# A change to a kernel

A Trainium2 kernel in raw Bass. Each change is traced through the code before it is run; then its result is given, and at the end why.

## The inputs

From the reference program:

~~~python
D_MODEL = 1024
BATCH = 1
SEQ = 2048
DEPTH = 1
DEC_BATCH = 8
DEC_SEQ = 8
PAST_LEN = 16384
PAGE_SIZE = 128
MIX_WIDTH = D_MODEL
POOL_WIDTH = MIX_WIDTH // 2
SSM_WIDTH = MIX_WIDTH - POOL_WIDTH
POOL_WINDOWS = (2, 4, 8, 16)
N_POOL_GROUPS = len(POOL_WINDOWS)
POOL_GROUP = POOL_WIDTH // N_POOL_GROUPS
POOL_BUF = max(POOL_WINDOWS) - 1
SSM_GROUP = 16
N_SSM_GROUPS = SSM_WIDTH // SSM_GROUP
SSM_STATE = 64
DT_MIN = 1e-3
DT_MAX = 1e-1
N_EXPERT_GROUPS = 4
EXPERTS_PER_GROUP = 4
N_EXPERTS = N_EXPERT_GROUPS * EXPERTS_PER_GROUP
EXPERT_TOP_K = 2
EXPERT_HIDDEN = 256
N_MOD = 6
EPS = 1e-6
kernel_name = 'hybrid_pool_s5_hmoe_adaln_step'
~~~

The reference program's inputs, by name, type and shape:

~~~text
x_prompt: float32 [1, 2048, 1024]
x_sample: float32 [8, 8, 1024]
c_prompt: float32 [1, 1024]
c_sample: float32 [8, 1024]
state_pool: float32 [1, 8, 15, 512]
state_ssm_re: float32 [1, 8, 32, 64]
state_ssm_im: float32 [1, 8, 32, 64]
w_ada: float32 [1, 1024, 6144]
b_ada: float32 [1, 6144]
norm1_g: float32 [1, 1024]
w_in: float32 [1, 1024, 1024]
pool_w: float32 [1, 4, 128, 128]
pool_scale: float32 [1, 512]
ssm_a_re: float32 [1, 32, 64]
ssm_a_im: float32 [1, 32, 64]
ssm_log_dt: float32 [1, 32]
ssm_b_re: float32 [1, 32, 64, 16]
ssm_b_im: float32 [1, 32, 64, 16]
ssm_c_re: float32 [1, 32, 16, 64]
ssm_c_im: float32 [1, 32, 16, 64]
ssm_d: float32 [1, 32, 16]
glu_w: float32 [1, 512, 512]
glu_b: float32 [1, 512]
w_out: float32 [1, 1024, 1024]
norm2_g: float32 [1, 1024]
router_w1: float32 [1, 1024, 4]
router_b1: float32 [1, 4]
router_w2: float32 [1, 4, 1024, 4]
router_b2: float32 [1, 4, 4]
exp_w_gate: float32 [1, 16, 1024, 256]
exp_w_up: float32 [1, 16, 1024, 256]
exp_w_down: float32 [1, 16, 256, 1024]
final_norm_g: float32 [1024]
~~~

## The kernel

This version passes the check below. Parts that the changes do not touch are left out, as marked.

~~~python
from contextlib import ExitStack
import numpy as np
import concourse.bass as bass
from concourse import mybir
F32 = mybir.dt.float32
F32R = mybir.dt.float32r
I32 = mybir.dt.int32
ALU = mybir.AluOpType
ACT = mybir.ActivationFunctionType
AX_X = mybir.AxisListType.X
P = 128
D = 1024
# ... lines 13 to 19 left out
TOK = TP + TS
# ... lines 21 to 24 left out
STEP = 8
NCH = TOK // STEP
PCH = TP // STEP
LOG_CH = PCH.bit_length() - 1
G = 32
GH = 16
NS = 64
PAIRS = G // 2
# ... lines 33 to 179 left out
def in_projection(k, a, s1, w_hi, w_lo, xraw, xn, ss, A1, B1, u_pool, u_ssm):
    nc = k.nc
    k.stage = "in_projection"
    with ExitStack() as st:
# ... lines 184 to 200 left out
        with nc.Block() as block:
            @block.sync
            def _(sp):
                for u in range(2):
                    sp.sem_inc(ust_out[u], 16)
                def stores(b, w):
                    for m in range(KD):
# ... lines 208 to 212 left out
                        else:
                            c0 = NSEQ + b * (BLK // STEP) if w == BLK else 0
                            dst = u_ssm[(m - QH) * P:(m - QH + 1) * P, :, bass.ds(c0, w // STEP)]
                            sp.dma_start(dst, ust[:, m % 2, 0:w].rearrange("p (s c) -> p s c", s=STEP)
# ... lines 217 to 230 left out
                for m in range(QH):
                    sp.dma_start(u_ssm[m * P:(m + 1) * P, :, 0:NSEQ], ust[:, 1, m * TS:(m + 1) * TS]
                                 .rearrange("p (s c) -> p s c", s=STEP)).then_inc(ust_out[1], 16)
# ... lines 234 to 236 left out
            def _(act):
# ... lines 238 to 253 left out
                def evac(b, m, w):
                    act.wait_ge(mm_done, MM0 + 8 * b + m + 1)
                    act.wait_ge(ust_out[m % 2], 16 * (4 * b + m // 2) + 16)
                    if m < QH:
                        act.copy(ust[:, m % 2, 0:w], psM[:, m % 2, 0:w]).then_inc(u_evac, 1)
                    else:
                        act.copy(ust[:, m % 2, 0:w].rearrange("p (s c) -> p c s", s=STEP),
                                 psM[:, m % 2, 0:w].rearrange("p (c s) -> p c s", s=STEP)).then_inc(u_evac, 1)
                for t in range(KD):
                    modulate(0, t, first=True)
                with act.Fori(0, NBLK - 1) as b:
                    for m in range(KD):
                        evac(b, m, BLK)
# ... lines 267 to 270 left out
                for m in range(KD):
                    evac(NBLK - 1, m, BLK)
# ... lines 273 to 280 left out
                act.copy(ust[:, 1, 0:QH * TS].rearrange("p (m s c) -> p m s c", m=QH, s=STEP),
                         psT[:, 0, QH * TS:2 * QH * TS].rearrange("p (m c s) -> p m s c", m=QH, s=STEP)
# ... lines 283 to 287 left out
                    hi = hT_hi[:, par, t, 0:w] if isinstance(par, int) else \
                        hT_hi[:, bass.ds(par, 1), t, 0:w].rearrange("p a n -> p (a n)")
                    lo = hT_lo[:, par, t, 0:w] if isinstance(par, int) else \
                        hT_lo[:, bass.ds(par, 1), t, 0:w].rearrange("p a n -> p (a n)")
                    dve.tensor_copy(hi, hf[:, t % 2, 0:w]).then_inc(hi_done, 1)
                    dve.wait_ge(hi_done, 8 * b + t + 1)
                    dve.tensor_tensor(lo, hf[:, t % 2, 0:w], hi.bitcast(F32), ALU.subtract).then_inc(lo_done, 1)
                for t in range(KD):
                    split(0, t, BLK, 0)
                with dve.Fori(0, NBLK - 1) as b:
                    normalise(dve, s1, b + 1, P, TPB, xraw, xn, ss)
                    dve.wait_ge(mm_done, MM0 + 8 * b)
                    for t in range(KD):
                        split(b + 1, t, BLK, (b + 1) & 1)
                normalise(dve, s1, NBLK, TS, 1, xraw, xn, ss)
                dve.wait_ge(mm_done, MM0 + 8 * (NBLK - 1))
                for t in range(KD):
                    dve.wait_ge(t_done, 8 * NBLK + t + 1)
                    ps = psT[:, t % 2, 0:TS].rearrange("p (q s) -> p q s", s=LSEQ)
                    h = hf[:, t % 2, 0:TS].rearrange("p (q s) -> p q s", s=LSEQ)
                    dve.tensor_tensor(h, ps, A1[:, t, 1:ROWS].unsqueeze(2).broadcast_to([P, NSEQ, LSEQ]),
                                      ALU.mult).then_inc(s1["hs"], 1)
                    dve.wait_ge(s1["hs"], t + 1)
                    dve.tensor_tensor(h, h, B1[:, t, 1:ROWS].unsqueeze(2).broadcast_to([P, NSEQ, LSEQ]),
                                      ALU.add).then_inc(hf_done, 1)
                    split(NBLK, t, TS, NBLK % 2)
                dve.wait_ge(mm_done, MM0 + 8 * NBLK + 1)
                dve.tensor_copy(u_s[:, 1, :], psM[0:TS, 1, :]).then_inc(us_done, 1)
            @block.tensor
            def _(pe):
                pe.sem_inc(mm_done, MM0)
                def turn(b, t, rows, tiles, first=False):
                    if t == 0:
                        pe.wait_ge(xn_done, b + 1)
                    if not (first and t < 2):
                        pe.wait_ge(hf_done, 8 * b + t - 1)
                    for j in range(tiles):
                        mm = pe.transpose(psT[:, t % 2, j * P:j * P + rows], xn[0:rows, j, t * P:(t + 1) * P],
                                          k.ident[0:rows, 0:rows])
                    mm.then_inc(t_done, 1)
                def product(b, m, w, par):
                    if m == 0:
                        pe.wait_ge(lo_done, 8 * b + 8)
                    pe.wait_ge(u_evac, UE0 + 8 * b + m - 1)
                    for t in range(KD):
                        r = [x[:, par, t, 0:w] if isinstance(par, int) else
                             x[:, bass.ds(par, 1), t, 0:w].rearrange("p a n -> p (a n)") for x in (hT_hi, hT_lo)]
                        mm = matmul3(pe, psM[:, m % 2, 0:w], w_hi[:, t, m * P:(m + 1) * P],
                                     w_lo[:, t, m * P:(m + 1) * P], r[0], r[1], t == 0, t == KD - 1)
                    mm.then_inc(mm_done, 1)
                for t in range(KD):
                    turn(0, t, P, TPB, first=True)
                with pe.Fori(0, NBLK - 1) as b:
                    for m in range(KD):
                        product(b, m, BLK, b & 1)
                        for t in t_steps(m):
                            turn(b + 1, t, P, TPB)
                for m in range(KD):
                    product(NBLK - 1, m, BLK, (NBLK - 1) % 2)
                    for t in t_steps(m):
                        turn(NBLK, t, TS, 1)
                pe.wait_ge(lo_done, 8 * (NBLK + 1))
                pe.wait_ge(u_evac, UE0 + 8 * NBLK)
                for n in range(2):
                    c = slice(n * BLK, (n + 1) * BLK)
                    for t in range(KD):
                        mm = matmul3(pe, psM[0:TS, n, :], hT_hi[:, NBLK % 2, t, 0:TS], hT_lo[:, NBLK % 2, t, 0:TS],
                                     w_hi[:, t, c], w_lo[:, t, c], t == 0, t == KD - 1)
                mm.then_inc(mm_done, 1)
                pe.wait_ge(us_done, 2)
                for m in range(KD):
                    mm = pe.transpose(psT[:, 0, m * TS:(m + 1) * TS], u_s[:, m // QH, m % QH * P:(m % QH + 1) * P],
                                      k.ident[0:TS, 0:TS])
                mm.then_inc(mm_done, 1)
TWO_PI = 6.283185307179586
TWO_PI_HI = 6.28125
TWO_PI_MID = float(np.float32(TWO_PI - TWO_PI_HI))
TWO_PI_LO = TWO_PI - TWO_PI_HI - TWO_PI_MID
LN2 = 0.6931471805599453
LN2_HI = 0.693359375
LN2_LO = LN2 - LN2_HI
EXP_C = [1 / 5040, 1 / 720, 1 / 120, 1 / 24, 1 / 6, 1 / 2, 1.0]
ROUND = 12582912.0
ADA_W = 128
ADA_FIRST = 2 * D
ADA_N = (6 * D - ADA_FIRST) // ADA_W
ZP = BUF + TP
ZS = BUF + LSEQ
def mixers(k, a, o, mod_d, u_pool, u_ssm, mix_d, g_d):
    nc = k.nc
    k.stage = "mixers"
    with ExitStack() as st:
        U = k.sb(st, "U", [P, G, NCH])
        H = k.sb(st, "H", [P, 2, PAIRS, NCH + 1])
        scratch = k.sb(st, "scratch", [P, 2, 2, PAIRS * P])
        T = k.sb(st, "T", [P, G, P])
        VB = k.sb(st, "VB", [P, 2, PAIRS, P])
        CL = k.sb(st, "CL", [P, 2, PAIRS, (STEP + 1) * GH])
        raw = k.sb(st, "raw3", [P, 2, KD, ADA_W])
        brow = k.sb(st, "brow3", [1, 2, ADA_W])
        ones = k.sb(st, "ones3", [1, ROWS])
        modrow = k.sb(st, "modrow", [ROWS, 2, ADA_W])
        z = k.sb(st, "z", [P, 3, ZP])
        zs = k.sb(st, "zs", [P, QH, NSEQ, ZS])
        ws = k.sb(st, "ws", [P, 2, NSEQ, ZS])
        pooled_s = k.sb(st, "pooled_s", [P, TS])
        yst = k.sb(st, "yst", [P, 2, NCH])
        pst = k.sb(st, "pst", [P, 2, BLK])
        pw = k.sb(st, "pw", [P, QH, P])
        pscale = k.sb(st, "pscale", [P, QH])
        cnt_i = k.sb(st, "cnt_i", [P, 16], I32)
        cnt = k.sb(st, "cnt", [P, QH + 1, 16])
        B = k.sb(st, "B", [P, 2, PAIRS, GH])
        Bb = k.sb(st, "Bb", [P, 2, PAIRS, GH])
        C = k.sb(st, "C", [P, 2, PAIRS, GH])
        h0 = k.sb(st, "h0", [P, 2, NSEQ, PAIRS])
        fin_s = k.sb(st, "fin_s", [P, 2, NSEQ, PAIRS])
        PW = k.sb(st, "PW", [P, 2, STEP + 1, PAIRS])
        sm = k.sb(st, "sm", [P, 24, PAIRS])
        ph = B[:].rearrange("p a k h -> p (a k h)")[:, 0:(LOG_CH + 2) * 2 * PAIRS].rearrange(
            "p (j a k) -> p j a k", j=LOG_CH + 2, a=2)
        dskip = k.sb(st, "dskip", [GH, G])
        dd = yst[:].rearrange("p a c -> p (a c)")[0:GH, 0:G * GH].rearrange("h (g e) -> h g e", g=G)
        Hf = H[:].rearrange("p a b c -> p (a b c)")
        crow = Hf[0:GH, 0:2 * G * NS].rearrange("h (a n) -> h a n", a=2)
        o1 = 2 * G * NS
        arow = Hf[0:PAIRS, o1:o1 + 3 * P].rearrange("k (a n) -> k a n", a=3)
        dtrow = Hf[0:PAIRS, o1 + 3 * P:o1 + 3 * P + 4]
        o2 = o1 + 3 * P + 4
        h0row = Hf[:, o2:o2 + 2 * P].rearrange("p (a n) -> p a n", a=2)
        o3 = o2 + 2 * P
        sprow = Hf[0:NSEQ * BUF, o3:o3 + HALF]
        o4 = o3 + HALF
        nprow = Hf[0:TS, o4:o4 + 2 * HALF].rearrange("p (a n) -> p a n", a=2)
        o5 = o4 + 2 * HALF
        ztail = Hf[:, o5:o5 + QH * BUF].rearrange("p (q j) -> p q j", q=QH)
        o6 = o5 + QH * BUF
        zsrow = Hf[:, o6:o6 + QH * TS].rearrange("p (q j) -> p q j", q=QH)
        WB = scratch[:, 0].rearrange("p a (k n) -> p a k n", k=PAIRS)
        tmp = scratch[:, 1]
        KK = scratch[0:GH, 1].rearrange("h a n -> h (a n)").rearrange("h (g n) -> h g n", g=G)
        E = scratch[:].rearrange("p a b n -> p (a b n)").rearrange("p (a k c) -> p a k c", a=2, k=PAIRS)
        rt = VB[:].rearrange("p a k n -> p (a k n)").rearrange("p (t k c) -> p t k c", t=8, k=2)
        finrow = rt[:, 6].rearrange("p k (a n) -> p (k a) n", n=P)
        psA = k.ps(st, "psA3", [P, 2, BLK])
        psX = k.ps(st, "psX3", [P, 4, BLK])
        psP = k.ps(st, "psP3", [P, 2, BLK])
        names = ("tab_in", "c3_in", "h0_in", "sp_in", "pw_in", "u3_in", "zs_in", "z_in", "dt_row",
                 "x_fill", "x_evac", "ada2_mm", "a_evac", "arg", "sins", "wb_ready", "cl_ready",
                 "kk_diag", "t_zero", "t_in", "dve3", "pool3", "cnt_i_ok", "cnt_ok", "pooled", "p_mm", "p_evac",
                 "h_ready", "h_fix", "np_out", "fin_out", "b3_in", "d3_in", "ones_ok", "z_head", "zt_in")
        s = {n: k.sem(n) for n in names}
        raw_in = [k.sem(f"raw3_in{i}") for i in range(2)]
        mod_out = [k.sem(f"mod_out{i}") for i in range(2)]
# ... lines 442 to 448 stand in the diff
        with nc.Block() as block:
            @block.sync
            def _(sp):
                for i, n in enumerate(("ssm_a_re", "ssm_a_im")):
                    sp.dma_start(arow[:, i, :], a[n][0].rearrange("(k g) p -> k (g p)", g=2)).then_inc(s["tab_in"], 16)
                sp.dma_start(dtrow[:, 0:2], a["ssm_log_dt"][0].rearrange("(k g) -> k g", g=2)).then_inc(s["tab_in"], 16)
                for i, n in enumerate(("ssm_c_re", "ssm_c_im")):
                    sp.dma_start(crow[:, i, :].rearrange("h (g p) -> h g p", g=G),
                                 a[n][0].rearrange("g h p -> h g p")).then_inc(s["c3_in"], 16)
                for i, n in enumerate(("ssm_b_re", "ssm_b_im")):
                    sp.dma_start(B[:, i], a[n][0].rearrange("(k g) p h -> (g p) k h", g=2)).then_inc(s["b3_in"], 16)
                sp.dma_start(sprow, a["state_pool"][0].rearrange("b j c -> (b j) c")).then_inc(s["sp_in"], 16)
                for i, n in enumerate(("state_ssm_re", "state_ssm_im")):
                    sp.dma_start(h0row[:, i, :], a[n][0].rearrange("b (k g) p -> (b k) (g p)", g=2)
                                 ).then_inc(s["h0_in"], 16)
                for q in range(QH):
                    sp.dma_start(zs[:, q, :, BUF:ZS], u_pool[q * P:(q + 1) * P, TP:TOK]
                                 .rearrange("p (b j) -> p b j", b=NSEQ)).then_inc(s["zs_in"], 16)
                sp.dma_start(zsrow, u_pool[:, TP:TOK].rearrange("(q p) j -> p q j", p=P)).then_inc(s["zt_in"], 16)
                sp.dma_start(ztail, u_pool[:, TP - BUF:TP].rearrange("(q p) j -> p q j", p=P)).then_inc(s["zt_in"], 16)
                sp.dma_start(dskip[:], a["ssm_d"][0].rearrange("g h -> h g"),
                             allow_slow_non_contiguous=True).then_inc(s["d3_in"], 16)
                sp.dma_start(pw[:], a["pool_w"][0].rearrange("q c d -> c q d")).then_inc(s["pw_in"], 16)
                sp.dma_start(pscale[:], a["pool_scale"][0].rearrange("(q p) -> p q", p=P),
                             allow_slow_non_contiguous=True).then_inc(s["pw_in"], 16)
                sp.dma_start(o["pool_s"][0, :, 0:BUF - LSEQ, :], a["state_pool"][0, :, LSEQ:BUF, :]).then_inc(s["np_out"], 16)
                ada = a["w_ada"][0].rearrange("(k p) n -> p k n", p=P)
                def ada_load(j, u):
                    c0 = sp.snap((j + u) * ADA_W + ADA_FIRST) if not isinstance(j, int) else (j + u) * ADA_W + ADA_FIRST
                    sp.wait_ge(s["ada2_mm"], j + u + 1)
                    sp.dma_start(raw[:, u], ada[:, :, bass.ds(c0, ADA_W)]).then_inc(raw_in[u], 16)
                    sp.dma_start(brow[:, u, :], a["b_ada"][:, bass.ds(c0, ADA_W)]).then_inc(raw_in[u], 16)
                for u in range(2):
                    ada_load(0, u)
                for i in range(STEP):
                    sp.dma_start(U[i * GH:(i + 1) * GH, :, :],
                                 u_ssm[:, STEP - 1 - i, :].rearrange("(g h) c -> h g c", h=GH)).then_inc(s["u3_in"], 16)
                with sp.Fori(2, ADA_N - 1, 2) as j:
                    for u in range(2):
                        ada_load(j, u)
            @block.gpsimd
            def _(pool):
                ch = Chain(pool, s["pool3"])
                pool.memset(ones[:], 1.0).then_inc(s["ones_ok"], 1)
                pool.memset(T[:], 0.0).then_inc(s["t_zero"], 1)
                pool.iota(cnt_i[:], [[1, 16]], base=1, channel_multiplier=0).then_inc(s["cnt_i_ok"], 1)
                pool.memset(z[:, 0, 0:BUF], 0.0).then_inc(s["z_head"], 1)
                pool.wait_ge(s["zs_in"], 16 * QH)
                pool.wait_ge(s["x_evac"], at["hist"] + 1)
                for q, w in enumerate(WINDOWS):
                    if q:
                        pool.wait_ge(s["p_mm"], 5 * q)
                    pool.dma_start(z[:, 0, BUF:ZP], u_pool[q * P:(q + 1) * P, 0:TP]).then_inc(s["z_in"], 16)
                    pool.wait_ge(s["z_in"], 16 * (q + 1))
                    pool.wait_ge(s["z_head"], 1)
                    zc, sc = z[:, 0], zs[:, q]
                    lag, slot = 1, 0
                    while lag < w:
                        zn, sn = z[:, 1 + slot % 2], ws[:, slot % 2]
                        b0 = 2 * lag - 1
                        pool.tensor_tensor(zn[:, b0:ZP], zc[:, b0:ZP], zc[:, b0 - lag:ZP - lag], ALU.add
                                           ).then_inc(s["pool3"], 1)
                        pool.tensor_tensor(sn[:, :, b0:ZS], sc[:, :, b0:ZS], sc[:, :, b0 - lag:ZS - lag], ALU.add
                                           ).then_inc(s["pool3"], 1)
                        ch.n += 2
                        pool.wait_ge(s["pool3"], ch.n)
                        zc, sc, lag, slot = zn, sn, 2 * lag, slot + 1
                    pool.wait_ge(s["cnt_ok"], 1)
                    pool.tensor_tensor(zc[:, BUF:BUF + 16], zc[:, BUF:BUF + 16], cnt[:, q, :], ALU.mult).then_inc(s["pool3"], 1)
                    pool.tensor_scalar(zc[:, BUF + 16:ZP], zc[:, BUF + 16:ZP], 1.0 / w, None, ALU.mult).then_inc(s["pool3"], 1)
                    pool.tensor_scalar(sc[:, :, BUF:ZS], sc[:, :, BUF:ZS], 1.0 / w, None, ALU.mult).then_inc(s["pool3"], 1)
                    ch.n += 3
                    pool.wait_ge(s["pool3"], ch.n)
                    pool.tensor_tensor(zc[:, BUF:ZP], zc[:, BUF:ZP], z[:, 0, BUF:ZP], ALU.subtract).then_inc(s["pooled"], 1)
                    pool.tensor_tensor(pooled_s[:].rearrange("p (b j) -> p b j", b=NSEQ), sc[:, :, BUF:ZS],
                                       zs[:, q, :, BUF:ZS], ALU.subtract).then_inc(s["pooled"], 1)
            @block.tensor
            def _(pe):
                pe.sem_inc(s["ada2_mm"], 2)
                pe.wait_ge(s["ones_ok"], 1)
                idt = k.ident
                def slot(n):
                    i = at[n]
                    if i >= 4:
                        pe.wait_ge(s["x_evac"], i - 3)
                    return psX[:, i % 4, :]
                def ada(j0, j1):
                    with pe.Fori(j0, j1 - 1, 2) as j:
                        for u in range(2):
                            pe.wait_ge(raw_in[u], 16 * j + 32)
                            pe.wait_ge(s["a_evac"], j + u + 1)
                            out = psA[0:ROWS, u, 0:ADA_W]
                            for t in range(KD):
                                pe.matmul(out, k.cT[:, t, :], raw[:, u, t, :], start=t == 0, stop=False)
                            pe.matmul(out, ones[0:1, :], brow[0:1, u, :], start=False, stop=True
                                      ).then_inc(s["ada2_mm"], 1)
                def pooled_product(q):
                    pe.wait_ge(s["pw_in"], 32)
                    pe.wait_ge(s["pooled"], 2 * q + 2)
                    src = z[:, 1 + q % 2]
                    for j, (c0, w) in enumerate(PB):
                        n = 5 * q + j
                        if n >= 2:
                            pe.wait_ge(s["p_evac"], n - 1)
                        rhs = src[:, BUF + c0:BUF + c0 + w] if w == BLK else pooled_s[:]
                        pe.matmul(psP[:, n % 2, 0:w], pw[:, q, :], rhs, start=True, stop=True).then_inc(s["p_mm"], 1)
                pe.wait_ge(s["sp_in"], 16)
                x = slot("hist")
                nh = NSEQ * BUF
                for q in range(QH):
                    mm = pe.transpose(x[:, q * nh:(q + 1) * nh], sprow[:, q * P:(q + 1) * P], idt[0:nh, 0:nh])
                mm.then_inc(s["x_fill"], 1)
                pe.wait_ge(s["c3_in"], 32)
                x = slot("C")
                for i in range(2):
                    for p in range(PAIRS):
                        c0 = (i * PAIRS + p) * GH
                        mm = pe.transpose(x[:, c0:c0 + GH], crow[:, i, p * P:(p + 1) * P], idt[0:GH, 0:GH])
                mm.then_inc(s["x_fill"], 1)
                pe.wait_ge(s["h0_in"], 32)
                x = slot("h0")
                for i in range(2):
                    mm = pe.transpose(x[:, i * P:(i + 1) * P], h0row[:, i, :], idt[:])
                mm.then_inc(s["x_fill"], 1)
                pe.wait_ge(s["zt_in"], 32)
                x = slot("np_s")
                for q in range(QH):
                    mm = pe.transpose(x[0:TS, q * P:(q + 1) * P], zsrow[:, q, :], idt[:])
                mm.then_inc(s["x_fill"], 1)
                x = slot("np_p")
                for q in range(QH):
                    mm = pe.transpose(x[0:BUF, q * P:(q + 1) * P], ztail[:, q, :], idt[:])
                mm.then_inc(s["x_fill"], 1)
                pe.wait_ge(s["dt_row"], 1)
                x = slot("tab")
                for i in range(3):
                    mm = pe.transpose(x[:, i * PAIRS:(i + 1) * PAIRS], arow[:, i, :], idt[0:PAIRS, 0:PAIRS])
                mm.then_inc(s["x_fill"], 1)
                ada(0, 8)
                pooled_product(0)
                pe.wait_ge(s["wb_ready"], 1)
                for f in range(8):
                    x = slot(f"VB{f}")
                    for j in range(4):
# ... lines 593 to 598 stand in the diff
                    for j in range(4):
                        p, g2 = 4 * (f // 2) + j, f % 2
                        r = slice(NS * g2, NS * g2 + NS)
                        for i in range(2):
# ... lines 603 to 617 stand in the diff
                pooled_product(3)
                pe.wait_ge(s["t_in"], 16 * STEP)
                for g in range(G):
                    p, g2 = divmod(g, 2)
                    pe.wait_ge(s["h_ready"], g // 4 + 1)
                    x = slot(f"Y{g}")[:, 0:NCH]
                    r = slice(NS * g2, NS * g2 + NS)
                    pe.matmul(x, T[:, g, :], U[:, g, :], start=True, stop=False)
                    for i in range(2):
                        mm = pe.matmul(x, CL[r, i, p, GH:], H[r, i, p, 0:NCH], start=False, stop=i == 1)
                    mm.then_inc(s["x_fill"], 1)
                x = slot("fin_p")
                for i in range(2):
                    mm = pe.transpose(x[0:PAIRS, i * P:(i + 1) * P], H[:, i, :, NCH], idt[:])
                mm.then_inc(s["x_fill"], 1)
                x = slot("fin_s")
                for i in range(2):
                    mm = pe.transpose(x[:, i * P:(i + 1) * P], fin_s[:, i].rearrange("p b k -> p (b k)"), idt[:])
                mm.then_inc(s["x_fill"], 1)
            @block.scalar
            def _(act):
                act.sem_inc(s["a_evac"], 2)
                for u in range(2):
                    act.sem_inc(mod_out[u], 16)
                def evac(n, out, rows=P, w=BLK, func=None, f=None):
                    i = at[n]
                    act.wait_ge(s["x_fill"], i + 1)
                    x = psX[0:rows, i % 4, 0:w]
                    if f:
                        x = f(x)
                    (act.activation(out, x, func) if func else act.copy(out, x)).then_inc(s["x_evac"], 1)
                def ada(j0, j1):
                    with act.Fori(j0, j1 - 1, 2) as j:
                        for u in range(2):
                            c0 = act.snap((j + u) * ADA_W + ADA_FIRST)
                            act.wait_ge(mod_out[u], 8 * j + 16)
                            act.wait_ge(s["ada2_mm"], j + u + 3)
                            act.copy(modrow[:, u, :], psA[0:ROWS, u, 0:ADA_W]).then_inc(s["a_evac"], 1)
                            act.wait_ge(s["a_evac"], j + u + 3)
                            act.dma_start(mod_d[:, bass.ds(c0, ADA_W)], modrow[:, u, :]).then_inc(mod_out[u], 16)
                def pooled_out(q):
                    for j, (c0, w) in enumerate(PB):
                        n = 5 * q + j
                        act.wait_ge(s["p_mm"], n + 1)
                        if n >= 2:
                            act.wait_ge(p_out[n % 2], 16 * (n // 2))
                        act.activation(pst[:, n % 2, 0:w], psP[:, n % 2, 0:w], ACT.Copy,
                                       scale=pscale[:, q:q + 1]).then_inc(s["p_evac"], 1)
                        act.wait_ge(s["p_evac"], n + 1)
                        act.dma_start(mix_d[q * P:(q + 1) * P, c0:c0 + w], pst[:, n % 2, 0:w]).then_inc(p_out[n % 2], 16)
                evac("hist", zs[:, :, :, 0:BUF],
                     w=QH * NSEQ * BUF, f=lambda x: x.rearrange("p (q b j) -> p q b j", q=QH, b=NSEQ))
                evac("C", C[:].rearrange("p a k h -> p (a k h)"))
                evac("h0", h0[:].rearrange("p a b k -> p (a b k)"), w=2 * P)
                evac("np_s", nprow[:, 0, :], rows=TS)
                evac("np_p", nprow[0:BUF, 1, :], rows=BUF)
                evac("tab", sm[:, 0:3, :].rearrange("p a k -> p (a k)"), w=3 * PAIRS)
                act.wait_ge(s["x_evac"], at["np_p"] + 1)
                act.dma_start(o["pool_s"][0, :, BUF - LSEQ:BUF, :], nprow[:, 0, :]).then_inc(s["np_out"], 16)
                act.dma_start(o["pool_p"][0, 0], nprow[0:BUF, 1, :]).then_inc(s["np_out"], 16)
                act.wait_ge(s["arg"], 1)
                act.activation(sm[:, 9, :], sm[:, 7, :], ACT.Sin)
                act.activation(sm[:, 10, :], sm[:, 8, :], ACT.Sin).then_inc(s["sins"], 1)
                ada(0, 8)
                pooled_out(0)
# ... lines 683 to 688 stand in the diff
                act.wait_ge(s["kk_diag"], 1)
                act.wait_ge(s["t_zero"], 1)
                for i in range(STEP):
# ... lines 692 to 701 stand in the diff
                pooled_out(3)
                for g in range(G):
                    if g >= 2:
                        act.wait_ge(y_out[g % 2], 16 * (g // 2))
                    evac(f"Y{g}", yst[:, g % 2, :], w=NCH, func=ACT.Gelu_apprx_tanh)
                    act.wait_ge(s["x_evac"], at[f"Y{g}"] + 1)
                    act.dma_start(g_d[g * GH:(g + 1) * GH, :, :].rearrange("h t c -> t h c"),
                                  yst[:, g % 2, :]).then_inc(y_out[g % 2], 16)
                evac("fin_p", finrow[0:PAIRS, 0:2, :].rearrange("p a n -> p (a n)"), rows=PAIRS, w=2 * P)
                evac("fin_s", finrow[:, 2:4, :].rearrange("p a n -> p (a n)"), w=2 * P)
                act.wait_ge(s["x_evac"], at["fin_s"] + 1)
                for i, n in enumerate(("re", "im")):
                    act.dma_start(o[n + "_p"][0, 0].rearrange("(k g) p -> k (g p)", g=2), finrow[0:PAIRS, i, :]
                                  ).then_inc(s["fin_out"], 16)
                    act.dma_start(o[n + "_s"][0].rearrange("b (k g) p -> (b k) (g p)", g=2), finrow[:, 2 + i, :]
                                  ).then_inc(s["fin_out"], 16)
                act.wait_ge(s["fin_out"], 64)
                for u in range(2):
                    act.wait_ge(y_out[u], 16 * (G // 2))
                    act.wait_ge(p_out[u], 16 * 10)
                    act.wait_ge(mod_out[u], 16 * (1 + ADA_N // 2))
            @block.vector
            def _(dve):
                ch = Chain(dve, s["dve3"])
                tt, ts, stt = dve.tensor_tensor, dve.tensor_scalar, dve.scalar_tensor_tensor
                def exp(out, x, t, ti):
                    ch.link(ts(t[0], x, 1.0 / LN2, ROUND, ALU.mult, ALU.add))
                    ch.link(ts(t[0], t[0], ROUND, None, ALU.subtract))
                    ch.link(stt(out=t[1], in0=t[0], scalar=-LN2_HI, in1=x, op0=ALU.mult, op1=ALU.add))
                    ch.link(stt(out=t[1], in0=t[0], scalar=-LN2_LO, in1=t[1], op0=ALU.mult, op1=ALU.add))
                    ch.link(ts(ti, t[0], 127.0, 1.0, ALU.add, ALU.max))
                    ch.link(ts(ti, ti, 23, None, ALU.logical_shift_left))
                    ch.link(ts(t[2], t[1], EXP_C[0], None, ALU.mult))
                    for c in EXP_C[1:]:
                        ch.link(stt(out=t[2], in0=t[2], scalar=c, in1=t[1], op0=ALU.add, op1=ALU.mult))
                    ch.link(stt(out=out, in0=t[2], scalar=1.0, in1=ti.bitcast(F32), op0=ALU.add, op1=ALU.mult))
                dve.wait_ge(s["tab_in"], 48)
                exp(dtrow[:, 2:4], dtrow[:, 0:2], [sm[0:PAIRS, j, 0:2] for j in (20, 21, 22)],
                    sm[0:PAIRS, 23, 0:2].bitcast(I32))
                dve.tensor_copy(arow[:, 2, :].rearrange("k (g p) -> k g p", g=2),
                                dtrow[:, 2:4].unsqueeze(2).broadcast_to([PAIRS, 2, NS])).then_inc(s["dt_row"], 1)
                dve.wait_ge(s["cnt_i_ok"], 1)
                ch.link(dve.tensor_copy(cnt[:, QH, :], cnt_i[:]))
                for q, w in enumerate(WINDOWS):
                    ins = ts(cnt[:, q, :], cnt[:, QH, :], float(w), None, ALU.min)
                ch.link(ins)
                dve.reciprocal(cnt[:, 0:QH, :], cnt[:, 0:QH, :]).then_inc(s["cnt_ok"], 1)
                dve.wait_ge(s["x_evac"], at["tab"] + 1)
                S = [sm[:, i, :] for i in range(24)]
                tt(S[3], S[0], S[2], ALU.mult)
                ch.link(tt(S[4], S[1], S[2], ALU.mult))
                ch.link(ts(S[11], S[4], 1.0 / TWO_PI, ROUND, ALU.mult, ALU.add))
                ch.link(ts(S[11], S[11], ROUND, None, ALU.subtract))
                ch.link(stt(out=S[7], in0=S[11], scalar=-TWO_PI_HI, in1=S[4], op0=ALU.mult, op1=ALU.add))
                ch.link(stt(out=S[7], in0=S[11], scalar=-TWO_PI_MID, in1=S[7], op0=ALU.mult, op1=ALU.add))
                ch.link(stt(out=S[7], in0=S[11], scalar=-TWO_PI_LO, in1=S[7], op0=ALU.mult, op1=ALU.add))
                ch.link(ts(S[7], S[7], 3.1415925, -3.1415925, ALU.min, ALU.max))
                ch.link(stt(out=S[8], in0=S[7], scalar=-1.0, in1=S[7], op0=ALU.mult, op1=ALU.max))
                ts(S[8], S[8], -1.0, TWO_PI / 4, ALU.mult, ALU.add).then_inc(s["arg"], 1)
                exp(S[5], S[3], [S[20], S[21], S[22]], S[23].bitcast(I32))
                ch.link(tt(S[6], S[5], S[5], ALU.mult))
                ch.link(tt(S[11], S[6], S[6], ALU.mult))
                ch.link(tt(S[6], S[11], S[11], ALU.mult))
                dve.wait_ge(s["sins"], 1)
                R, I = (lambda j: PW[:, 0, j, :]), (lambda j: PW[:, 1, j, :])
                dve.memset(PW[:, 0, 0, :], 1.0)
                dve.memset(PW[:, 1, 0, :], 0.0)
                tt(R(1), S[5], S[10], ALU.mult)
                ch.link(tt(I(1), S[5], S[9], ALU.mult))
                def cmul(outr, outi, ar, ai, br, bi, t, neg_i=False):
                    tt(t[0], ar, br, ALU.mult)
                    tt(t[1], ai, bi, ALU.mult)
                    tt(t[2], ar, bi, ALU.mult)
                    ch.link(tt(t[3], ai, br, ALU.mult))
                    tt(outr, t[0], t[1], ALU.subtract)
                    if neg_i:
                        ch.link(stt(out=outi, in0=t[2], scalar=-1.0, in1=t[3], op0=ALU.mult, op1=ALU.subtract))
                    else:
                        ch.link(tt(outi, t[2], t[3], ALU.add))
                m = 1
                while m < STEP:
                    bc = [PW[:, i, m:m + 1, :].broadcast_to([P, m, PAIRS]) for i in range(2)]
                    t4 = [tmp[:, 0, j * STEP * PAIRS:j * STEP * PAIRS + m * PAIRS].rearrange("p (m k) -> p m k", m=m)
                          for j in range(4)]
                    cmul(PW[:, 0, m + 1:2 * m + 1, :], PW[:, 1, m + 1:2 * m + 1, :], PW[:, 0, 1:m + 1, :],
# ... lines 787 to 806 left out
                for hp in range(2):
# ... lines 808 to 811 left out
                    pb = [PW[:, i, 0:STEP, ks].rearrange("p t k -> p k t").unsqueeze(3).broadcast_to([P, 8, STEP, GH])
                          for i in range(2)]
                    bb = [Bb[:, i, ks].unsqueeze(2).broadcast_to([P, 8, STEP, GH]) for i in range(2)]
# ... lines 815 to 818 left out
                for hp in range(4):
                    ks = slice(4 * hp, 4 * hp + 4)
                    n = 4 * (STEP + 1) * GH
                    t4 = [tmp.rearrange("p a n -> p (a n)")[:, j * n:(j + 1) * n].rearrange("p (k t h) -> p k t h", k=4, h=GH)
                          for j in range(4)]
                    pb = [PW[:, i, :, ks].rearrange("p t k -> p k t").unsqueeze(3).broadcast_to([P, 4, STEP + 1, GH])
                          for i in range(2)]
                    cb = [C[:, i, ks].unsqueeze(2).broadcast_to([P, 4, STEP + 1, GH]) for i in range(2)]
# ... lines 827 to 830 left out
                ch.link(tt(dd, dskip[:].unsqueeze(2).broadcast_to([GH, G, GH]),
                           k.ident[0:GH, 0:GH].unsqueeze(1).broadcast_to([GH, G, GH]), ALU.mult))
# ... lines 833 to 847 left out
                tt(KK[:, :, 0:GH], KK[:, :, 0:GH], dd, ALU.add).then_inc(s["kk_diag"], 1)
                dve.wait_ge(s["t_in"], 16 * STEP)
                dve.tensor_copy(E[:, 0, :, 0], ph[:, 2, 0, :])
                ch.link(dve.tensor_copy(E[:, 1, :, 0], ph[:, 2, 1, :]))
                dve.wait_ge(s["x_evac"], at[f"V{2 * PAIRS - 1}"] + 1)
                vb = VB[:].rearrange("p a k n -> p (a k n)")
# ... lines 854 to 861 left out
                p8 = [PW[:, i, STEP:STEP + 1, :].broadcast_to([P, NSEQ, PAIRS]) for i in range(2)]
# ... lines 863 to 865 left out
                for i in range(2):
                    ins = tt(fin_s[:, i], fin_t[:, i], H[:, i, :, 1:NSEQ + 1].rearrange("p k b -> p b k"), ALU.add)
                ch.link(ins)
                for i in range(2):
                    dve.tensor_copy(H[:, i, :, 0:NSEQ].rearrange("p k b -> p b k"), h0[:, i])
                    ins = dve.memset(H[:, i, :, NSEQ:NSEQ + 1], 0.0)
                ch.link(ins)
                n0, PER = ch.n, 8
                with dve.Fori(0, PAIRS - 1, 2) as p0:
                    ch.base, ch.n = p0 * (PER // 2) + n0, 0
                    hr, hi = [H[:, i, bass.ds(p0, 2), NSEQ + 1:NCH + 1] for i in range(2)]
# ... lines 877 to 884 left out
                    for j in range(2):
                        rho = sm[:, 6, bass.ds(p0 + j, 1)].broadcast_to([P, PCH])
                        for i in range(2):
                            row = H[:, i, bass.ds(p0 + j, 1), NSEQ + 1:NCH + 1].rearrange("p a c -> p (a c)")
# ... lines 889 to 898 left out
def glu(k, a, g_d, mix_d, wo_hi, wo_lo):
    nc = k.nc
    k.stage = "glu"
    CB = BLK // STEP
    with ExitStack() as st:
# ... lines 904 to 921 left out
        with nc.Block() as block:
            def g_load(sp, b, u, w):
                c0 = b * CB + NSEQ if w == BLK else 0
                for q in range(QH):
                    sp.dma_start(gf[:, u, q, 0:w].rearrange("p (s c) -> p s c", s=STEP),
                                 g_d[q * P:(q + 1) * P, :, bass.ds(c0, w // STEP)]).then_inc(g_in[u], 16)
# ... lines 928 to 983 left out
            def _(dve):
# ... lines 985 to 992 left out
                for b in range(NBLK + 1):
                    u, w = b % 2, BLK if b < NBLK else TS
                    for m in range(QH):
# ... lines 996 to 1006 left out
                        dve.tensor_tensor(mo[:, n % 2, 0:w].rearrange("p (c s) -> p s c", s=STEP),
                                          gf[:, b % 3, m, 0:w].rearrange("p (s c) -> p s c", s=STEP),
                                          sg[:, n % 2, 0:w].rearrange("p (s c) -> p s c", s=STEP),
# ... lines 1010 to 1706 left out
def combine(k, a, o, x2_d, o_d, mod_d, pos):
# ... lines 1708 to 1711 left out
    with ExitStack() as st:
# ... lines 1713 to 1716 left out
        g2 = k.sb(st, "g2", [P, 2, D])
# ... lines 1718 to 1725 left out
        with nc.Block() as block:
            @block.sync
            def _(sp):
                sp.dma_start(g2[:, 0, :], mod_d[0:1, 5 * D:6 * D].broadcast_to([P, D])).then_inc(rows_in, 16)
                sp.dma_start(g2[0:TS, 1, :], mod_d[1:ROWS, 5 * D:6 * D].unsqueeze(1).broadcast_to([NSEQ, LSEQ, D])
# ... lines 1731 to 1767 left out
            def _(dve):
                dve.wait_ge(rows_in, 48)
                tt = dve.tensor_tensor
                def add(t):
# ... lines 1772 to 1778 left out
                    tt(y[r, u, :], y[r, u, :], g2[r, kind, :], ALU.mult).then_inc(gated, 1)
# ... lines 1780 to 1802 left out
def hybrid_step(nc, a, o):
    with ExitStack() as s0:
# ... lines 1805 to 1808 left out
        u_ssm = k.dram("u_ssm", [HALF, STEP, NCH])
        mod_d = k.dram("mod_d", [ROWS, 6 * D])
        mix_d = k.dram("mix_d", [D, TOK])
        g_d = k.dram("g_d", [HALF, STEP, NCH])
# ... lines 1813 to 1843 left out
_OUTS = [("y_prompt", (1, TP, D)), ("y_sample", (NSEQ, LSEQ, D)), ("pool_p", (1, 1, BUF, HALF)),
         ("pool_s", (1, NSEQ, BUF, HALF)), ("re_p", (1, 1, G, NS)), ("im_p", (1, 1, G, NS)),
         ("re_s", (1, NSEQ, G, NS)), ("im_s", (1, NSEQ, G, NS))]
# ... lines 1847 to 1857 left out
~~~

## The check

Each version is built for the chip and then run in the instruction-level simulator with its race detector on. The run must end, and the outputs must be finite and agree with the reference within bounds. A version can fail by a data race, a semaphore race, a deadlock, NaN or inf, wrong values, a read of memory that it has not written, or a refusal by the build. The simulator fills memory that was never written with NaN and refuses most reads of bytes that still belong to an earlier tile.

## Change 1, to the kernel above

~~~diff
--- before.py
+++ after.py
@@ -442,7 +442,7 @@
         y_out = [k.sem(f"y_out{i}") for i in range(2)]
         p_out = [k.sem(f"p_out{i}") for i in range(2)]
         order = ["hist", "C", "h0", "np_s", "np_p", "tab"] + [f"VB{i}" for i in range(8)] + \
-            [f"KK{i}" for i in range(8)] + [f"V{i}" for i in range(2 * PAIRS)] + [f"Y{i}" for i in range(G)] + \
+            [f"V{i}" for i in range(2 * PAIRS)] + [f"KK{i}" for i in range(8)] + [f"Y{i}" for i in range(G)] + \
             ["fin_p", "fin_s"]
         at = {n: i for i, n in enumerate(order)}
         PB = [(j * BLK, BLK) for j in range(NBLK)] + [(TP, TS)]
@@ -593,6 +593,15 @@
                         i, p = divmod(4 * f + j, PAIRS)
                         mm = pe.transpose(x[:, j * P:(j + 1) * P], WB[:, i, p, :], idt[:])
                     mm.then_inc(s["x_fill"], 1)
+                pe.wait_ge(s["u3_in"], 16 * STEP)
+                for p in range(PAIRS):
+                    for i in range(2):
+                        x = slot(f"V{2 * p + i}")
+                        for g2 in range(2):
+                            mm = pe.matmul(x[NS * g2:NS * g2 + NS, 0:NCH], VB[:, i, p, NS * g2:NS * g2 + NS],
+                                           U[:, 2 * p + g2, :], start=True, stop=True)
+                        mm.then_inc(s["x_fill"], 1)
+                pooled_product(1)
                 pe.wait_ge(s["cl_ready"], 1)
                 for f in range(8):
                     x = slot(f"KK{f}")
@@ -603,15 +612,6 @@
                             mm = pe.matmul(x[0:GH, j * P:(j + 1) * P], Bb[r, i, p, :], CL[r, i, p, 0:P],
                                            start=i == 0, stop=i == 1)
                     mm.then_inc(s["x_fill"], 1)
-                pooled_product(1)
-                pe.wait_ge(s["u3_in"], 16 * STEP)
-                for p in range(PAIRS):
-                    for i in range(2):
-                        x = slot(f"V{2 * p + i}")
-                        for g2 in range(2):
-                            mm = pe.matmul(x[NS * g2:NS * g2 + NS, 0:NCH], VB[:, i, p, NS * g2:NS * g2 + NS],
-                                           U[:, 2 * p + g2, :], start=True, stop=True)
-                        mm.then_inc(s["x_fill"], 1)
                 ada(8, 16)
                 pooled_product(2)
                 ada(16, 32)
@@ -683,6 +683,10 @@
                 for f in range(8):
                     i, p = divmod(4 * f, PAIRS)
                     evac(f"VB{f}", VB[:, i, p:p + 4, :].rearrange("p k n -> p (k n)"))
+                act.wait_ge(s["np_out"], 48)
+                for p in range(PAIRS):
+                    for i in range(2):
+                        evac(f"V{2 * p + i}", H[:, i, p, 1:NCH + 1], w=NCH)
                 for f in range(8):
                     evac(f"KK{f}", KK[:, 8 * (f // 2) + f % 2:8 * (f // 2) + 8:2, :], rows=GH,
                          f=lambda x: x.rearrange("h (g n) -> h g n", n=P))
@@ -692,10 +696,6 @@
                     t = STEP - 1 - i
                     act.dma_start(T[i * GH:(i + 1) * GH, :, t * GH:P], KK[:, :, 0:P - t * GH]).then_inc(s["t_in"], 16)
                 pooled_out(1)
-                act.wait_ge(s["np_out"], 48)
-                for p in range(PAIRS):
-                    for i in range(2):
-                        evac(f"V{2 * p + i}", H[:, i, p, 1:NCH + 1], w=NCH)
                 ada(8, 16)
                 pooled_out(2)
                 ada(16, 32)
~~~

### Trace

1. The hunks in order.
- `order`: the V names take indices 14 to 45, KK 46 to 53. VB stays at 6 to 13 and Y starts at 54. This sets the slots `psX[:, i % 4, :]` and every `x_fill`/`x_evac` count.
- PE, added: `u3_in` wait, 32 V fills (reading VB and U), then `pooled_product(1)`, all ahead of `pe.wait_ge(s["cl_ready"], 1)` and the KK fills.
- PE, removed: the same block after the KK fills.
- ACT, added: `np_out` wait and 32 V evacuations into H, ahead of the KK evacuations.
- ACT, removed: the same evacuations after `pooled_out(1)`. The call `pooled_out(1)` itself stays after the KK evacuations and the T DMAs.

2. Index order. PE fills VB, V, KK, then Y; ACT evacuates VB, V, KK, then Y. Both match the new `order`, so on each side the counts rise by one in sequence. V0 is index 14 in bank 2, KK0 is 46 in bank 2, KK7 is 53 in bank 1, and Y0 is 54 in bank 2.

3. Does a V matmul read VB before ACT has written it? V0 uses `VB[:, 0, 0]`, from VB0 (index 6). `slot("V0")` runs `pe.wait_ge(s["x_evac"], i - 3)`, a wait for 11, which covers indices 0 to 10, thus VB0 to VB4. V1 uses `VB[:, 1, 0]`, from VB4, and waits for 12. V3 waits for 14, after which all eight VB evacuations are in. V8 (index 22) waits for 19. V31 (index 45) waits for 42. Every needed block is covered. U is held by `pe.wait_ge(s["u3_in"], 16 * STEP)`; SP reaches those loads because `ada2_mm` is preset to 2 and `ada_load(0, u)` asks for 1 and 2.

4. Does the earlier write of `H[:, i, p, 1:NCH + 1]` hit live aliases (`crow`, `arow`, `h0row`, `sprow`, `zsrow`, `ztail`, `nprow`)? All of those transposes precede "tab" on PE, and ACT has already waited for `x_fill` of "tab" (6) and VB7 (14). The Trainium skill's PSUM page says matmuls start and complete in program order, so those reads are over. `dtrow` is read on DVE before `dt_row`, which PE waits on before the "tab" transposes. The `nprow` DMAs are covered by the moved `act.wait_ge(s["np_out"], 48)`, with exactly three DMAs of 16 adding up to it. This closes on the printed accesses.

5. Can the V stretch itself run to the end? V4 (index 18) waits for `x_evac` 15, which V0's evacuation gives; ACT stands in its V loop then. V31 waits for 42, which index 41 gives. ACT's V31 evacuation needs `x_fill` 46, which PE's V31 fill gives. The stretch ends with `x_fill` = 46 and `x_evac` = 46.

6. `pooled_product(1)` at its new place on PE. It first needs `pooled` >= 4; the Pool engine gets there for q=1 through `p_mm` >= 5 (from `pooled_product(0)`), `z_in` and `cnt_ok`, none of which depends on KK. Then n runs from 5 to 9, five entries of PB as `n = 5 * q + j` states, with `pe.wait_ge(s["p_evac"], n - 1)`:
- n=5 asks for 4, n=6 asks for 5; ACT's `pooled_out(0)` gave 5. Both pass.
- n=7 asks for 6. The sixth increment comes from n=5 in `pooled_out(1)` on ACT.

Where is ACT? After V31 it goes to `evac("KK0", ...)`, whose `act.wait_ge(s["x_fill"], i + 1)` asks for 47. Is there another source of 47? Each `x_fill` increment printed is the end of a PE slot fill; the 47th is KK0's fill. That stands after `pooled_product(1)` in the PE block, so PE must first pass n=7, 8 and 9.

Is there another source of `p_evac`? Only `pooled_out` increments it in the printed code; `sem_inc` presets exist for `ada2_mm`, `a_evac` and `mod_out`, not for it. ACT and PE each run their own instruction stream in program order, so ACT cannot jump to `pooled_out(1)`. PE waits on ACT's `p_evac` 6 and ACT waits on PE's `x_fill` 47: a closed cycle on every schedule. Before the change both sides had KK ahead of pooled 1, which kept the orders paired.

7. Remaining places. DVE cannot release either side: `kk_diag` follows the KK products, and its wait stands behind the KK evacuations on ACT. `dve.wait_ge(s["x_evac"], at[f"V{2 * PAIRS - 1}"] + 1)` now asks for 46 rather than 54, but it comes after the `t_in` wait, which needs the KK evacuations. Lines 833 to 847 are left out, but they stand on the DVE stream and none of it need be assumed. The `psP` pair is untouched: n=5 and n=6 fill both banks and n=7 wants bank 1 again.

8. Weighing. The VB, U and H accesses moved earlier are covered by steps 3 to 5. The PE order V, pooled 1, KK against the ACT order V, KK, pooled 1 stops at n=7 for certain, with `p_evac` at 5 and `x_fill` at 46. The forecast is a deadlock, met before any output of the KK, T or Y stages.

Verdict before the run: it deadlocks (chance of passing: 2 in 100).

### Result

The version deadlocked.

~~~text
DeadlockException: Deadlock detected!
simulate(): machine quiescent with 28 timeline(s) still parked — deadlock:
  core 0 I-1569: parked on SemWait { wait: SyncWait { sync_type: semaphore, id: 156, ant_name: Some("p_mm"), wait_mode: sem_ge_imm, wait_value: Some(10), wait_reg: None }, receive_overhead_ns: 8 }
  core 0 I-1863: parked on SemWait { wait: SyncWait { sync_type: semaphore, id: 157, ant_name: Some("p_evac"), wait_mode: sem_ge_imm, wait_value: Some(6), wait_reg: None }, receive_overhead_ns: 29 }
  core 0 I-2373: parked on SemWait { wait: SyncWait { sync_type: semaphore, id: 140, ant_name: Some("x_fill"), wait_mode: sem_ge_imm, wait_value: Some(47), wait_reg: None }, receive_overhead_ns: 8 }
[cut]
~~~

## Trying a fix

Step 6 found this fault: `p_evac` 6 is PE's wait at n=7, `x_fill` 47 ACT's at KK0; `p_mm` 10 is Pool's at q=2, a follower. The message is cut. PE must take `pooled_product(1)` after KK, matching ACT; V stays ahead of KK.

~~~diff
--- before.py
+++ after.py
@@ -602,5 +602,4 @@
                                            U[:, 2 * p + g2, :], start=True, stop=True)
                         mm.then_inc(s["x_fill"], 1)
-                pooled_product(1)
                 pe.wait_ge(s["cl_ready"], 1)
                 for f in range(8):
@@ -613,4 +612,5 @@
                                            start=i == 0, stop=i == 1)
                     mm.then_inc(s["x_fill"], 1)
+                pooled_product(1)
                 ada(8, 16)
                 pooled_product(2)
~~~

PE now fills KK0 to KK7 without asking for `p_evac`, so ACT passes `x_fill` 47 to 54, the T copies follow, and `pooled_out(1)` meets `pooled_product(1)`. No index or count moves. The remaining risk is a left-out DVE line that touches H or VB early or leaned on KK preceding V; the printed waits use `at`, so they follow the new order. A pass is likely. Chance of passing: 91 in 100.

The patched version passed the check.

The run confirms that PE taking `pooled_product(1)` after KK completes the check with V still ahead of KK; the patched version was not run on a chip. The patch cures the fault and adds no wait. It gives up the place of pooled 1 before KK on PE. Moving ACT's `pooled_out(1)` ahead of the KK evacuations would pair the queues too, untested. The forecast's left-out DVE lines were named only as a risk.

## Why change 1 failed

Two in-order queues deadlock when each waits for an increment that stands behind the other's wait; this follows from the code and the message. Before the change the pairing of the two queues' order, with KK ahead of pooled 1 on both, protected these lines. A chip would hang too: the Trainium skill's hang page names unsatisfiable semaphore waits as a cause.

The trace in hindsight. The forecast was right. Step 6 decided it, by following n=5 to n=7 on PE and asking where ACT stood. Step 1 calls the lines removed from PE the same block, but there `pooled_product(1)` stood ahead of the `u3_in` wait and the V fills, not after them. One sentence of step 4 is inexact: the transposes of `arow` are the "tab" fill itself and do not precede it, but ACT's wait for that fill covers them all the same.

The checks in steps 3 to 5 on VB, U and H concern order that the patched version keeps, so its pass supports them in the simulator; step 5's claim that the V stretch ends is also confirmed by the message, since ACT parks at the first KK evacuation. Step 7 noted the lines left out of the DVE block but did not rest the finding on them.

To carry over. When a block of fills or products moves on one engine's queue, write the new order of every producer call beside the order of its consumer calls on the other engine, and check that with a buffer of fixed depth no producer needs a consumer standing behind a later producer's result.
